# Start-up of the layer kernel: placement and load order of the first projection weights, an early activation-table load and PE warm-up matmuls

A Trainium2 kernel in raw Bass, reviewed for correctness before it was run.

## The reference

~~~python
import math
import jax, jax.numpy as jnp
from jax import lax
import numpy as np
D_MODEL = 1024
BATCH = 1
SEQ = 512
DEPTH = 2
CHUNK = 64
N_MIXERS = 3
Q_BLOCK = 128
EPS = 1e-6
ROPE_THETA = 10000.0
NEG = -1e30
H_A = 16
DH_A = 64
H_IDX = 8
D_IDX = 64
D_IDX_ROPE = 32
TOPK_MAX = 256
T5_BUCKETS = 32
T5_MAX_DIST = 128
A_IN = 3 * H_A * DH_A + H_IDX * D_IDX + D_IDX + H_IDX
H_B = 16
Q_LORA = 256
KV_LORA = 128
QK_NOPE = 64
QK_ROPE = 32
V_DIM = 64
B_DOWN = Q_LORA + KV_LORA + QK_ROPE
H_C = 16
DH_C = 64
LEFT_CHUNKS = 8
REL_MAX_PAST = 128
REL_SPAN = REL_MAX_PAST + CHUNK
D_FF = 2816
CONV_W = 3
N_A = (DEPTH + 2) // N_MIXERS
N_B = (DEPTH + 1) // N_MIXERS
N_C = DEPTH // N_MIXERS
kernel_name = 'hybrid_chunk_causal_dsa_mla_band_convffn'
def rms_norm(x, g):
    xf = x.astype(jnp.float32)
    y = xf * lax.rsqrt(jnp.mean(xf * xf, axis=-1, keepdims=True) + EPS)
    return (y * g.astype(jnp.float32)).astype(x.dtype)
def rope_tables(seq, dim, dtype):
    inv = 1.0 / (ROPE_THETA ** (jnp.arange(0, dim, 2, dtype=jnp.float32) / dim))
    ang = jnp.arange(seq, dtype=jnp.float32)[:, None] * inv[None, :]
    return jnp.cos(ang).astype(dtype), jnp.sin(ang).astype(dtype)
def rope_tail(x, n_rot, cos, sin):
    xp, xr = x[..., :-n_rot], x[..., -n_rot:]
    x1, x2 = jnp.split(xr, 2, axis=-1)
    rot = jnp.concatenate([x1 * cos - x2 * sin, x1 * sin + x2 * cos], axis=-1)
    return jnp.concatenate([xp, rot], axis=-1)
def t5_bucket(rel):
    nb = T5_BUCKETS // 2
    max_exact = nb // 2
    n = jnp.abs(rel)
    large = max_exact + (jnp.log(jnp.maximum(n, 1).astype(jnp.float32) / max_exact)
                         / math.log(T5_MAX_DIST / max_exact) * (nb - max_exact)).astype(jnp.int32)
    large = jnp.minimum(large, nb - 1)
    return jnp.where(rel > 0, nb, 0) + jnp.where(n < max_exact, n, large)
def chunk_limit(pos):
    return (pos // CHUNK + 1) * CHUNK
def mixer_a(h, w_in, q_g, k_g, kidx_g, w_out, t5_bias):
    B, S, _ = h.shape
    topk = min(TOPK_MAX, S // 4)
    hd = H_A * DH_A
    q, k, v, qi, ki, wi = jnp.split(
        h @ w_in, [hd, 2 * hd, 3 * hd, 3 * hd + H_IDX * D_IDX, 3 * hd + H_IDX * D_IDX + D_IDX], axis=-1)
    q = rms_norm(q.reshape(B, S, H_A, DH_A), q_g)
    k = rms_norm(k.reshape(B, S, H_A, DH_A), k_g)
    v = v.reshape(B, S, H_A, DH_A)
    cos, sin = rope_tables(S, D_IDX_ROPE, h.dtype)
    qi = rope_tail(qi.reshape(B, S, H_IDX, D_IDX), D_IDX_ROPE, cos[:, None, :], sin[:, None, :])
    ki = rope_tail(rms_norm(ki, kidx_g), D_IDX_ROPE, cos, sin)
    pos = jnp.arange(S, dtype=jnp.int32)
    gather = jax.vmap(lambda arr, ib: arr[ib])
    def block(i):
        t0 = i * Q_BLOCK
        qb = lax.dynamic_slice_in_dim(q, t0, Q_BLOCK, axis=1)
        qib = lax.dynamic_slice_in_dim(qi, t0, Q_BLOCK, axis=1)
        wib = lax.dynamic_slice_in_dim(wi, t0, Q_BLOCK, axis=1)
        tq = t0 + jnp.arange(Q_BLOCK, dtype=jnp.int32)
        lim = chunk_limit(tq)
        sc = jnp.einsum('bqhd,bsd->bqhs', qib, ki).astype(jnp.float32) * (D_IDX ** -0.5)
        score = jnp.einsum('bqhs,bqh->bqs', jax.nn.relu(sc), wib.astype(jnp.float32)) * (H_IDX ** -0.5)
        score = jnp.where((pos[None, :] < lim[:, None])[None], score, -jnp.inf)
        _, idx = lax.top_k(score, topk)
        valid = idx < lim[None, :, None]
        ks = gather(k, idx)
        vs = gather(v, idx)
        logits = jnp.einsum('bqhd,bqkhd->bhqk', qb, ks).astype(jnp.float32) * (DH_A ** -0.5)
        bias = t5_bias[t5_bucket(idx - tq[None, :, None])]
        logits = logits + jnp.transpose(bias, (0, 3, 1, 2)).astype(jnp.float32)
        logits = jnp.where(valid[:, None], logits, NEG)
        p = jax.nn.softmax(logits, axis=-1).astype(vs.dtype)
        return jnp.einsum('bhqk,bqkhd->bqhd', p, vs)
    out = lax.map(block, jnp.arange(S // Q_BLOCK))
    out = jnp.transpose(out, (1, 0, 2, 3, 4)).reshape(B, S, hd)
    return out @ w_out
def mixer_b(h, w_down, qa_g, kva_g, w_uq, w_ukv, q_g, k_g, w_out):
    B, S, _ = h.shape
    cq, ckv, kr = jnp.split(h @ w_down, [Q_LORA, Q_LORA + KV_LORA], axis=-1)
    q = (rms_norm(cq, qa_g) @ w_uq).reshape(B, S, H_B, QK_NOPE + QK_ROPE)
    kv = (rms_norm(ckv, kva_g) @ w_ukv).reshape(B, S, H_B, QK_NOPE + V_DIM)
    k_nope, v = kv[..., :QK_NOPE], kv[..., QK_NOPE:]
    k = jnp.concatenate([k_nope, jnp.broadcast_to(kr[:, :, None, :], (B, S, H_B, QK_ROPE))], axis=-1)
    cos, sin = rope_tables(S, QK_ROPE, h.dtype)
    q = rope_tail(rms_norm(q, q_g), QK_ROPE, cos[:, None, :], sin[:, None, :])
    k = rope_tail(rms_norm(k, k_g), QK_ROPE, cos[:, None, :], sin[:, None, :])
    pos = jnp.arange(S, dtype=jnp.int32)
    scale = (QK_NOPE + QK_ROPE) ** -0.5
    def block(i):
        t0 = i * Q_BLOCK
        qb = lax.dynamic_slice_in_dim(q, t0, Q_BLOCK, axis=1)
        lim = chunk_limit(t0 + jnp.arange(Q_BLOCK, dtype=jnp.int32))
        logits = jnp.einsum('bqhd,bshd->bhqs', qb, k).astype(jnp.float32) * scale
        logits = jnp.where((pos[None, :] < lim[:, None])[None, None], logits, NEG)
        p = jax.nn.softmax(logits, axis=-1).astype(v.dtype)
        return jnp.einsum('bhqs,bshd->bqhd', p, v)
    out = lax.map(block, jnp.arange(S // Q_BLOCK))
    out = jnp.transpose(out, (1, 0, 2, 3, 4)).reshape(B, S, H_B * V_DIM)
    return out @ w_out
def mixer_c(h, w_in, q_g, k_g, rel_bias, w_out):
    B, S, _ = h.shape
    q, k, v = jnp.split(h @ w_in, 3, axis=-1)
    q = rms_norm(q.reshape(B, S, H_C, DH_C), q_g)
    k = rms_norm(k.reshape(B, S, H_C, DH_C), k_g)
    v = v.reshape(B, S, H_C, DH_C)
    pad = LEFT_CHUNKS * CHUNK
    band = pad + CHUNK
    kp = jnp.pad(k, ((0, 0), (pad, 0), (0, 0), (0, 0)))
    vp = jnp.pad(v, ((0, 0), (pad, 0), (0, 0), (0, 0)))
    qi = jnp.arange(CHUNK, dtype=jnp.int32)
    kj = jnp.arange(band, dtype=jnp.int32)
    dist = qi[:, None] - kj[None, :] + pad
    bias = rel_bias[:, jnp.clip(dist, -(CHUNK - 1), REL_MAX_PAST) + CHUNK - 1].astype(jnp.float32)
    scale = DH_C ** -0.5
    def chunk(c):
        t0 = c * CHUNK
        qc = lax.dynamic_slice_in_dim(q, t0, CHUNK, axis=1)
        kc = lax.dynamic_slice_in_dim(kp, t0, band, axis=1)
        vc = lax.dynamic_slice_in_dim(vp, t0, band, axis=1)
        key_ok = (t0 - pad + kj) >= 0
        logits = jnp.einsum('bqhd,bkhd->bhqk', qc, kc).astype(jnp.float32) * scale + bias
        logits = jnp.where(key_ok[None, None, None, :], logits, NEG)
        p = jax.nn.softmax(logits, axis=-1).astype(vc.dtype)
        return jnp.einsum('bhqk,bkhd->bqhd', p, vc)
    out = lax.map(chunk, jnp.arange(S // CHUNK))
    out = jnp.transpose(out, (1, 0, 2, 3, 4)).reshape(B, S, H_C * DH_C)
    return out @ w_out
def conv_ffn(h, w_up, conv_w, conv_b, w_down):
    S = h.shape[1]
    u = h @ w_up
    up = jnp.pad(u, ((0, 0), (CONV_W - 1, 0), (0, 0)))
    u = conv_b + sum(conv_w[j] * up[:, j:j + S] for j in range(CONV_W))
    gate, val = jnp.split(u, 2, axis=-1)
    return (jax.nn.silu(gate) * val) @ w_down
def setup_inputs(seed: int = 0) -> dict:
    key = jax.random.key(seed)
    ks = iter(jax.random.split(key, 32))
    f32 = jnp.float32
    def dense(shape, fan_in):
        return jax.random.normal(next(ks), shape, f32) * fan_in ** -0.5
    def gain(shape):
        return 1.0 + 0.05 * jax.random.normal(next(ks), shape, f32)
    def small(shape, s):
        return s * jax.random.normal(next(ks), shape, f32)
    return {
        'x': jax.random.normal(next(ks), (BATCH, SEQ, D_MODEL), f32),
        'norm_mix': gain((DEPTH, D_MODEL)),
        'norm_ffn': gain((DEPTH, D_MODEL)),
        't5_bias': small((T5_BUCKETS, H_A), 0.5),
        'a_w_in': dense((N_A, D_MODEL, A_IN), D_MODEL),
        'a_q_norm': gain((N_A, DH_A)),
        'a_k_norm': gain((N_A, DH_A)),
        'a_kidx_norm': gain((N_A, D_IDX)),
        'a_w_out': dense((N_A, H_A * DH_A, D_MODEL), H_A * DH_A),
        'b_w_down': dense((N_B, D_MODEL, B_DOWN), D_MODEL),
        'b_q_a_norm': gain((N_B, Q_LORA)),
        'b_kv_a_norm': gain((N_B, KV_LORA)),
        'b_w_uq': dense((N_B, Q_LORA, H_B * (QK_NOPE + QK_ROPE)), Q_LORA),
        'b_w_ukv': dense((N_B, KV_LORA, H_B * (QK_NOPE + V_DIM)), KV_LORA),
        'b_q_norm': gain((N_B, QK_NOPE + QK_ROPE)),
        'b_k_norm': gain((N_B, QK_NOPE + QK_ROPE)),
        'b_w_out': dense((N_B, H_B * V_DIM, D_MODEL), H_B * V_DIM),
        'c_w_in': dense((N_C, D_MODEL, 3 * H_C * DH_C), D_MODEL),
        'c_q_norm': gain((N_C, DH_C)),
        'c_k_norm': gain((N_C, DH_C)),
        'c_rel_bias': small((N_C, H_C, REL_SPAN), 0.5),
        'c_w_out': dense((N_C, H_C * DH_C, D_MODEL), H_C * DH_C),
        'f_w_up': dense((DEPTH, D_MODEL, 2 * D_FF), D_MODEL),
        'f_conv_w': dense((DEPTH, CONV_W, 2 * D_FF), CONV_W),
        'f_conv_b': small((DEPTH, 2 * D_FF), 0.01),
        'f_w_down': dense((DEPTH, D_FF, D_MODEL), D_FF),
    }
def reference(x, norm_mix, norm_ffn, t5_bias,
              a_w_in, a_q_norm, a_k_norm, a_kidx_norm, a_w_out,
              b_w_down, b_q_a_norm, b_kv_a_norm, b_w_uq, b_w_ukv, b_q_norm, b_k_norm, b_w_out,
              c_w_in, c_q_norm, c_k_norm, c_rel_bias, c_w_out,
              f_w_up, f_conv_w, f_conv_b, f_w_down):
    for layer in range(DEPTH):
        h = rms_norm(x, norm_mix[layer])
        kind = layer % N_MIXERS
        j = layer // N_MIXERS
        if kind == 0:
            m = mixer_a(h, a_w_in[j], a_q_norm[j], a_k_norm[j], a_kidx_norm[j], a_w_out[j], t5_bias)
        elif kind == 1:
            m = mixer_b(h, b_w_down[j], b_q_a_norm[j], b_kv_a_norm[j], b_w_uq[j], b_w_ukv[j],
                        b_q_norm[j], b_k_norm[j], b_w_out[j])
        else:
            m = mixer_c(h, c_w_in[j], c_q_norm[j], c_k_norm[j], c_rel_bias[j], c_w_out[j])
        x = x + m
        x = x + conv_ffn(rms_norm(x, norm_ffn[layer]), f_w_up[layer], f_conv_w[layer],
                         f_conv_b[layer], f_w_down[layer])
    return x
_drawn_inputs = setup_inputs
def setup_inputs(seed=0):
    import zlib
    import numpy as np
    out = dict(_drawn_inputs(seed))
    spreads = {}
    factors = {'a_q_norm': 5.39,
     'a_k_norm': 5.29,
     'b_q_a_norm': 8.0,
     'b_kv_a_norm': 5.328,
     'b_q_norm': 8.0,
     'b_k_norm': 8.0,
     'f_conv_b': 5.37}
    for name, (base, spread) in spreads.items():
        noise = np.random.default_rng([zlib.crc32(name.encode()), seed]).standard_normal(out[name].shape)
        drawn = base * np.exp(spread * noise) if base else spread * noise
        out[name] = __import__('jax').numpy.asarray(drawn.astype(out[name].dtype))
    for name, factor in factors.items():
        out[name] = (out[name] * factor).astype(out[name].dtype)
    return out
~~~

## The kernel before

This version passed the check below.

Parts that the change does not touch are left out, as marked.

~~~python
from contextlib import ExitStack
import numpy as np
import concourse.bass as bass
from concourse import mybir
F32 = mybir.dt.float32
F32R = mybir.dt.float32r
BF16 = mybir.dt.bfloat16
ALU = mybir.AluOpType
ACT = mybir.ActivationFunctionType
AX = mybir.AxisListType.X
P = 128
S = 512
D = 1024
KD = D // P
T = S // P
CHUNK = 64
EPS = 1e-6
NEG = -1e30
SCORE_OUT = -3.0e38
SCORE_TAKEN = -3.3e38
SCORE_CUT = -3.2e38
BIG = 3.0e38
H = 16
DH = 64
PAIRS = H // 2
H_IDX = 8
D_IDX = 64
ROT = 32
HALF = ROT // 2
TOPK = min(256, S // 4)
A_QI = 3 * D
A_KI = A_QI + H_IDX * D_IDX
A_SMALL = D_IDX + H_IDX
A_IN = A_KI + A_SMALL
Q_LORA = 256
KV_LORA = 128
B_DOWN = Q_LORA + KV_LORA + ROT
DB = DH + ROT
QW = H * DB
FF = 2816
FT = FF // P
CT = 2 * FT
UP_STEPS = FT // 2
SLOT = 2048
BLOCK_N = [128 * (b + 1) for b in range(T)]
ROW = sum(BLOCK_N)
UNITS = 3 * PAIRS
U_PARTS = (((1, 0, 256), (0, 256, 128)), ((2, 0, 384),), ((3, 0, 512),))
U_COLS = (384, 384, 512)
U_MASK = (0, 384, 768)
MASK_AT = {1: 0, 0: 256, 2: 384, 3: 768}
MIX_AT = (((1, 0), (1, 1), (0, 0)), ((2, 0), (2, 1), (2, 2)), ((3, 0), (3, 1), (3, 2), (3, 3)))
V_KIDX = 36 + 4 * 2 * CT
V_LAT = V_KIDX + D_IDX + 2 * ROT
V_COLS = V_LAT + Q_LORA + KV_LORA
C_COLS = P + 2 * T * HALF
SUMS_BANK = (4, 0, 4, 0)
AHEAD = 5
G_MIX, G_FFN = 0, 16
G_AQ, G_AK, G_BQ, G_BK = 32, 33, 34, 35
G_COLS = 36
U_A = 0
U_AOUT = U_A + 16
U_UP = [U_AOUT + KD, 0]
U_DOWN = [U_UP[0] + 2 * UP_STEPS, 0]
U_B = U_DOWN[0] + FT
U_BOUT = U_B + 6
U_UP[1] = U_BOUT + KD
U_DOWN[1] = U_UP[1] + 2 * UP_STEPS
U_END = U_DOWN[1] + FT
A_CHUNKS = [(A_KI, A_SMALL, "ki"), (A_QI, 512, "qi"), (0, 512, "q"), (512, 512, "q"),
            (D, 512, "k"), (D + 512, 512, "k"), (2 * D, 512, "v"), (2 * D + 512, 512, "v")]
ROUNDS = TOPK // 8
POOL_LO = (U_A + 6, U_A + 16)
TOPK_BEFORE = {3: 4, 4: 8, 5: 8, 6: 9}
TOPK_AMONG = {3: 4, 4: 5, 5: 5, 6: 5}
QI_FROM = 1
assert sum(TOPK_BEFORE.values()) + sum(TOPK_AMONG.values()) == 3 * ROUNDS
ORDER = {0: tuple(range(KD)), 1: (4, 5, 6, 7, 0, 1, 2, 3), 2: (2, 3, 0, 1, 4, 5, 6, 7),
# ... lines 80 to 114 left out
def hybrid_layers_kernel(nc, xt, vectors, t5_bias, a_in_wide, a_in_small, a_w_out, b_w_down, b_w_uq,
                         b_w_ukv, b_w_out, f_up, f_w_down, constants, bucket_of, out):
    bias_rows = nc.dram_tensor("bias_rows", [H, 640], F32, kind="Internal").ap()
    bias_tiles = nc.dram_tensor("bias_tiles", [H, P, S], F32, kind="Internal").ap()
    with ExitStack() as ctx:
        def sb(name, shape, dt=F32, scope=ctx):
            return scope.enter_context(nc.sbuf_tensor(name, shape, dt))
        def sem(name):
            return ctx.enter_context(nc.semaphore(name))
# ... lines 124 to 192 left out
        ps = ctx.enter_context(nc.psum_tensor("ps", [P, 8, 512], F32))
# ... lines 194 to 213 left out
        SC_AT = {1: 0, 2: 256, 3: 640}
# ... lines 215 to 282 left out
        pb_lat = sem("pb_lat")
        pb_krot = sem("pb_krot")
        pb_cT, pb_chi, pb_clo = sem("pb_cT"), sem("pb_chi"), sem("pb_clo")
        m_mm = sem("m_mm")
        m_sq = sem("m_sq")
        m_red = sem("m_red")
        m_root = sem("m_root")
        kss_ok = sem("kss_ok")
        m_raw_act, m_raw_dve = sem("m_raw_act"), sem("m_raw_dve")
        m_rot = sem("m_rot")
        m_tok = sem("m_tok")
        m_tp = sem("m_tp")
        q_ev, v_ev = sem("q_ev"), sem("v_ev")
        k_ev_act, k_ev_dve = sem("k_ev_act"), sem("k_ev_dve")
        corner_ok = sem("corner_ok")
        a_out_v = a_w_out[0].rearrange("(k p) n -> k p n", p=P)
        b_out_v = b_w_out[0].rearrange("(k p) n -> k p n", p=P)
        b_uq_v = b_w_uq[0].rearrange("(k p) n -> k p n", p=P)
        down_v = [f_w_down[l].rearrange("(k p) n -> k p n", p=P) for l in range(2)]
        block = ctx.enter_context(nc.Block())
        @block.sync
        def _(sp):
            def load(u, src, dst=None, k=None):
                s = u % 2 if k is None else k
                if not isinstance(u, int) or u >= 2:
                    sp.wait_ge(w_lo_done, u - 1)
                sp.dma_start(dst if dst is not None else raw[:, s, :], src).then_inc(w_raw[s], 16)
            sp.dma_start(gain, vectors[:, 0:G_COLS]).then_inc(v_in, 16)
            sp.dma_start(xT[:, 0:2, :], xt[:, 0:2, :]).then_inc(x_in[0], 16)
            for s in range(2):
                load(U_A + s, a_in_small[s], raw[:, s, 0:4 * A_SMALL])
            sp.dma_start(bucket, bucket_of).then_inc(b_in, 16)
            sp.dma_start(t5, t5_bias).then_inc(b_in, 16)
            for j in range(1, 4):
                sp.dma_start(xT[:, 2 * j:2 * j + 2, :], xt[:, 2 * j:2 * j + 2, :]).then_inc(x_in[j], 16)
            sp.wait_ge(w_lo_done, U_A + 1)
            sp.dma_start(raw[:, 0, 0:D], a_in_wide[0, 0, :, 0:D]).then_inc(w_first, 16)
            sp.dma_start(raw[:, 0, D:SLOT], a_in_wide[0, 0, :, D:SLOT]).then_inc(w_raw[0], 16)
            sp.dma_start(vec[:, G_COLS:V_COLS], vectors[:, G_COLS:V_COLS]).then_inc(c_in, 16)
            sp.dma_start(con[:], constants).then_inc(c_in, 16)
            load(U_A + 3, a_in_wide[0, 1])
            for c in range(2, len(A_CHUNKS)):
                for s in range(2):
                    load(U_A + 2 * c + s, a_in_wide[c - 1, s])
                if c == 2:
                    sp.wait_ge(rows_sb, 2)
                    sp.dma_start(bias_rows, bias_sb).then_inc(bias_out, 16)
                if c == 3:
                    sp.wait_ge(bias_out, 16)
                    sp.dma_start(bias_tiles, bass.AP(bias_rows.tensor, P - 1, [[640, H], [-1, P], [1, S]]))\
                      .then_inc(bias_out, 16)
            for k in range(2):
                load(U_AOUT + k, a_out_v[k], raw[:, k, 0:D])
            def load_toep(i, e):
                sp.dma_start(toep[i % 2][e][:, :], bias_tiles[2 * i + e]).then_inc(toep_in[i % 2][e], 16)
            sp.wait_ge(bias_out, 32)
            sp.wait_ge(pa_half, len(A_CHUNKS))
            load_toep(0, 0)
            load_toep(0, 1)
            load_toep(1, 0)
            sp.wait_ge(pa_done, rows_done(len(A_CHUNKS) - 1, T - 1))
            load_toep(1, 1)
            for i in range(2, PAIRS):
                for e in range(2):
                    sp.wait_ge(l_ok[0], 6 * (i - 2) + 5 + e)
                    load_toep(i, e)
            for k in range(2, KD):
                load(U_AOUT + k, a_out_v[k], raw[:, k % 2, 0:D])
            def load_ffn(l):
                with sp.Fori(0, UP_STEPS) as i:
                    for s in range(2):
                        load(U_UP[l] + 2 * i + s, f_up[l, i, s], raw[:, s, :], s)
                with sp.Fori(0, FT // 2) as i:
                    for s in range(2):
                        load(U_DOWN[l] + 2 * i + s, down_v[l][2 * i + s], raw[:, s, 0:D], s)
            load_ffn(0)
            load(U_B, b_w_down[0].rearrange("p (a n) -> p a n", a=2),
                 raw[:, 0, :].rearrange("p (a n) -> p a n", a=2)[:, :, 0:2 * B_DOWN])
            load(U_B + 1, b_w_down[1], raw[:, 1, 0:4 * B_DOWN])
            for s in range(2):
                load(U_B + 2 + s, b_uq_v[s], raw[:, s, 0:QW])
            for s in range(2):
                load(U_B + 4 + s, b_w_ukv[0, :, s * D:(s + 1) * D], raw[:, s, 0:D])
            for k in range(KD):
                load(U_BOUT + k, b_out_v[k], raw[:, k % 2, 0:D])
            load_ffn(1)
            for k in range(KD):
                sp.wait_ge(x_new[4], k + 1)
                sp.dma_start(out[:, k, :], xT[:, k, :]).then_inc(out_sem, 16)
            sp.wait_ge(out_sem, 16 * KD)
        @block.gpsimd
        def _(pool):
            chain = Chain(pool, pool_seq)
            pool.memset(ones[:], 1.0).then_inc(zeroed, 1)
            pool.memset(eps[:], EPS).then_inc(zeroed, 1)
            chain.then_wait(pool.memset(corner[:], 0.0))
            pool.memset(corner[0:CHUNK, S - CHUNK:S], NEG).then_inc(corner_ok, 1)
            pool.wait_ge(v_in, 16)
            pool.wait_ge(c_in, 16 * 2)
            def rotate(lead, x1, x2, c, s, done):
                n = lead * HALF
# ... lines 384 to 388 left out
                chain.then_wait(pool.tensor_tensor(x2, x2, c, ALU.mult))
                chain.then_wait(pool.tensor_tensor(x1, x1, t1, ALU.subtract))
                ins = pool.tensor_tensor(x2, x2, t2, ALU.add)
                if done is None:
# ... lines 393 to 417 left out
            for u in range(POOL_LO[0], POOL_LO[1]):
                pool.wait_ge(w_hi_done, u + 1)
                pool.wait_ge(w_lo_done, u)
                s = u % 2
                pool.tensor_tensor(w_lo[:, s, :], raw[:, s, :], w_hi[:, s, :].bitcast(F32), ALU.subtract)\
                    .then_inc(w_lo_done, 1)
            for u in range(UNITS):
                normed(0, u)
# ... lines 426 to 446 left out
                normed(1, u)
        @block.scalar
        def _(sc):
            chain = Chain(sc, act_seq)
            def hi(u, free=None, n=None, k=None):
                s = u % 2 if k is None else k
                n = unit_words(u) if n is None else n
                sc.wait_ge(w_raw[s], 8 * (u - s) + 16)
                if free is not None:
                    sc.wait_ge(*free)
                sc.activation(w_hi[:, s, 0:n], raw[:, s, 0:n], ACT.Copy).then_inc(w_hi_done, 1)
            def features_hi(n, k, gain_at):
                if n == 0:
                    sc.wait_ge(x_in[k // 2], 16)
                else:
                    sc.wait_ge(x_new[n], ORDER[n].index(k) + 1)
                sc.activation(h_hi[:, k, :], xT[:, k, :], ACT.Identity,
                              scale=gain[:, gain_at + k:gain_at + k + 1]).then_inc(hi_ok[n], 1)
            def square_of(n, k):
                sc.activation(sq[:, k, :], xT[:, k, :], ACT.Square).then_inc(sq_ok, 1)
            def table(function):
                chain.then_wait(sc.activation(warm[:], eps[:], function))
            def root_of_mean(n):
                sc.wait_ge(zeroed, 2)
                sc.wait_ge(ss_ok, n + 1)
                sc.activation(std[:], ps[:, SUMS_BANK[n], 0:T], ACT.Sqrt, bias=eps[:, 0:1], scale=1.0 / D)\
                    .then_inc(std_ok, 1)
            sc.wait_ge(v_in, 16)
            for k in range(KD):
                features_hi(0, k, G_MIX)
                if k < 2:
                    hi(k)
            sc.wait_ge(rows_mm, 1)
            sc.activation(bias_sb[:, 0:512], ps[0:H, 5, :], ACT.Copy).then_inc(rows_sb, 1)
            sc.activation(bias_sb[:, 512:640], ps[0:H, 6, 0:128], ACT.Copy).then_inc(rows_sb, 1)
            for k in range(KD):
                square_of(0, k)
                if k == 1:
                    sc.wait_ge(w_first, 16)
                    sc.wait_ge(pa_half, 1)
                    sc.activation(w_hi[:, 0, 0:D], raw[:, 0, 0:D], ACT.Copy).then_inc(w_first_hi, 1)
                if k == 2:
                    sc.wait_ge(w_raw[0], 32)
                    sc.activation(w_hi[:, 0, D:SLOT], raw[:, 0, D:SLOT], ACT.Copy).then_inc(w_hi_done, 1)
                if k == 4:
                    sc.wait_ge(ki_mm, 1)
                    sc.activation(ki_feat, ps[0:A_SMALL, 7, :], ACT.Copy).then_inc(ki_out, 1)
            hi(3, (ki_mm, 1))
            sc.wait_ge(ki_mm, 2)
            sc.activation(ki_raw, ps[:, 7, :].rearrange("p (t n) -> p t n", t=T)[:, :, 0:A_SMALL],
                          ACT.Copy).then_inc(ki_out, 1)
            sqn = 0
            tpn = 0
            def square(t, n, c):
                nonlocal sqn
                sc.wait_ge(pa_done, rows_done(c, t))
                if sqn:
                    sc.wait_ge(pa_ss, sqn)
                sc.activation(a_sq[:, 0:n], ps[:, t, 0:n], ACT.Square,
                              scale=rstd[:, t:t + 1]).then_inc(pa_sq, 1)
                sqn += 1
                sc.wait_ge(pa_ss, sqn)
                sc.activation(hr[:, 0, 0:8], hs[:, 0, 0:8], ACT.Sqrt, bias=eps[:, 0:1],
                              scale=1.0 / DH).then_inc(pa_root, 1)
            def turned_out(kind, half, t):
                nonlocal tpn
                tpn += 1
                sc.wait_ge(tp_done, tpn)
                bank = ps[:, 4 + t, :].rearrange("p (h n) -> p h n", n=P)
                cols = slice(t * P, (t + 1) * P)
                if kind == "qi":
                    sc.activation(qiT[:, :, cols], bank, ACT.Copy).then_inc(tp_out, 1)
                elif kind == "ki":
                    sc.activation(kiT, ps[:, 4, :], ACT.Copy).then_inc(tp_out, 1)
                elif kind == "q":
                    sc.activation(qT[:, 4 * half:4 * half + 4, cols], bank, ACT.Identity,
                                  scale=q_scale[:, 0:1]).then_inc(tp_out, 1)
                else:
                    sc.activation(act[:, 8 + 4 * half:12 + 4 * half, cols], bank, ACT.Copy)\
                        .then_inc(tp_out, 1)
            def exps(n, u, e):
# ... lines 528 to 590 left out
            def pair_out(n, i):
                sc.wait_ge(o_ok[n], i + 1)
                sc.activation(act[:, i, :], ps[:, 7, :], ACT.Copy).then_inc(o_out[n], 1)
            def act_hi(n, kk, b, first):
                if not first:
                    sc.wait_ge(r_used[n], kk - 1)
                sc.activation(a_hi[:, b, :], act[:, kk, :], ACT.Copy).then_inc(r_hi[n], 1)
            def attention(n):
                for s in range(UNITS):
# ... lines 600 to 613 left out
            def onto_residual(n, u0, tiles, n_next, gain_at, nxt):
# ... lines 615 to 618 left out
                if n_next < 4:
                    half = unit_words(nxt) // 2
                    sc.wait_ge(w_raw[0], 8 * nxt + 16)
                    sc.activation(w_hi[:, 0, D:D + half], raw[:, 0, D:D + half], ACT.Copy).then_inc(w_hi_upper, 1)
                    order = ORDER[n_next]
                    for j, k in enumerate(order):
# ... lines 625 to 636 left out
            def feed_forward(l):
# ... lines 638 to 646 left out
                def step(i, first=False, last=False):
                    if first:
                        hi(U_UP[l] + 2, (f_done[l], 2))
                        sc.wait_ge(bc_ok, l + 1)
                        sc.activation(rbc[:], ps[:, 1, :], ACT.Copy).then_inc(rbc_ok, 1)
                    tap2(i, 0, first)
                    tap2(i, 1, first)
# ... lines 654 to 688 left out
            def latents_hi(t):
                sc.wait_ge(pb_cT, t + 1)
                bank, cols = ps[:, 4 + t, 0:3 * P].rearrange("p (j n) -> p j n", n=P), slice(t * P, (t + 1) * P)
                sc.activation(cq_hi[:, :, cols], bank[:, 0:2, :], ACT.Copy).then_inc(pb_chi, 1)
                sc.activation(ckv_hi[:, cols], bank[:, 2, :], ACT.Copy).then_inc(pb_chi, 1)
            latent_roots(0)
            latent_roots(1)
# ... lines 696 to 712 left out
            def heads_from_bank(g, c):
# ... lines 714 to 718 left out
                if g >= 4:
                    sc.activation(v[:, t, c * 256:(c + 1) * 256].rearrange("p (h d) -> p h d", d=DH),
                                  bank[:, :, DH:2 * DH], ACT.Copy).then_inc(v_ev, 1)
                if c < 2:
                    if g >= 3:
                        sc.wait_ge(m_tp, 4 * (g - 2))
                    tok = tok96[:, g % 3, :].rearrange("p (h d) -> p h d", d=DB)
                    sc.activation(tok[:, 4 * c:4 * c + 4, 0:w], bank[:, :, 0:w], ACT.Copy).then_inc(m_raw_act, 1)
                sc.activation(b_sq[:, c, 0:4 * w].rearrange("p (h d) -> p h d", d=w), bank[:, :, 0:w],
                              ACT.Square).then_inc(m_sq, 1)
# ... lines 729 to 734 left out
            for g in range(11):
                if g == 2:
                    sc.wait_ge(w_raw[0], 8 * (U_B + 4) + 16)
                    sc.activation(kv_hi[:], raw[:, 0, 0:D], ACT.Copy).then_inc(w_hi_done, 1)
                if g == 4:
                    hi(U_B + 5, (m_mm, 16))
# ... lines 741 to 763 left out
        def _(dve):
            chain = Chain(dve, dve_seq)
            def lo(u, n=None, k=None):
                if isinstance(u, int):
                    if POOL_LO[0] <= u < POOL_LO[1]:
                        return
                    if u == POOL_LO[1]:
                        dve.wait_ge(w_lo_done, u)
                s = u % 2 if k is None else k
                n = unit_words(u) if n is None else n
                dve.wait_ge(w_hi_done, u + 1)
                dve.tensor_tensor(w_lo[:, s, 0:n], raw[:, s, 0:n], w_hi[:, s, 0:n].bitcast(F32), ALU.subtract)\
                    .then_inc(w_lo_done, 1)
            def prepare_lo(n, k, gain_at):
                dve.wait_ge(hi_ok[n], ORDER[n].index(k) + 1)
                dve.scalar_tensor_tensor(h_lo[:, k, :], xT[:, k, :], gain[:, gain_at + k:gain_at + k + 1],
                                         h_hi[:, k, :].bitcast(F32), ALU.mult, ALU.subtract)\
                    .then_inc(lo_ok[n], 1)
            def total_squares(n):
                dve.wait_ge(sq_ok, KD * (n + 1))
                for m in (4, 2):
                    chain.then_wait(dve.tensor_tensor(sq[:, 0:m, :], sq[:, 0:m, :], sq[:, m:2 * m, :], ALU.add))
                dve.tensor_tensor(sq[:, 0, :], sq[:, 0, :], sq[:, 1, :], ALU.add).then_inc(sq_total, 1)
            def token_rstd(n):
                dve.wait_ge(std_ok, n + 1)
                dve.reciprocal(rstd[:], std[:]).then_inc(rstd_ok, 1)
                dve.wait_ge(rstd_ok, n + 1)
            dve.wait_ge(v_in, 16)
            chain.then_wait(dve.scalar_tensor_tensor(q_scale[:, 0:1], gain[:, G_AQ:G_AQ + 1], DH ** -0.5,
                                                     gain[:, G_AK:G_AK + 1], ALU.mult, ALU.mult))
            chain.then_wait(dve.memset(q_scale[:, 1:2], DB ** -0.5))
            chain.then_wait(dve.scalar_tensor_tensor(q_scale[0:DH, 1:2], gain[0:DH, G_BQ:G_BQ + 1], DB ** -0.5,
                                                     gain[0:DH, G_BK:G_BK + 1], ALU.mult, ALU.mult))
            for k in range(KD):
                prepare_lo(0, k, G_MIX)
                if k < 2:
                    lo(k)
            dve.wait_ge(w_first_hi, 1)
            dve.tensor_tensor(w_lo[:, 0, 0:D], raw[:, 0, 0:D], w_hi[:, 0, 0:D].bitcast(F32), ALU.subtract)\
                .then_inc(w_first_lo, 1)
            dve.wait_ge(w_hi_done, 3)
            dve.tensor_tensor(w_lo[:, 0, D:SLOT], raw[:, 0, D:SLOT], w_hi[:, 0, D:SLOT].bitcast(F32),
                              ALU.subtract).then_inc(w_lo_done, 1)
            lo(3)
            dve.wait_ge(c_in, 16 * 2)
            def head_factors():
                chain.then_wait(dve.reciprocal(hf[:, 0, 0:8], hr[:, 0, 0:8]))
            def rotate_queries(t):
                qv = qi_tok[0][:, t, :].rearrange("p (h d) -> p h d", d=D_IDX)
                x1, x2 = qv[:, :, 32:48], qv[:, :, 48:64]
                c = cos[:, t, :].unsqueeze(1).to_broadcast([P, H_IDX, HALF])
                s = sin[:, t, :].unsqueeze(1).to_broadcast([P, H_IDX, HALF])
                t1, t2 = (qi_tmp[:, j, :].rearrange("p (h f) -> p h f", f=HALF) for j in range(2))
                dve.tensor_tensor(t1, x2, s, ALU.mult)
                chain.then_wait(dve.tensor_tensor(t2, x1, s, ALU.mult))
                dve.tensor_tensor(x1, x1, c, ALU.mult)
                chain.then_wait(dve.tensor_tensor(x2, x2, c, ALU.mult))
                dve.tensor_tensor(x1, x1, t1, ALU.subtract).then_inc(qi_rot, 1)
                dve.tensor_tensor(x2, x2, t2, ALU.add).then_inc(qi_rot, 1)
                dve.wait_ge(qi_rot, 2 * (t + 1 - QI_FROM))
            def topk_round(r):
                b, q = 1 + r // ROUNDS, r % ROUNDS
                at, n = SC_AT[b], BLOCK_N[b]
                left = score[:, at:at + n] if q == 0 else work[:, at:at + n]
# ... lines 828 to 832 left out
            def logits(n, u):
                i, slot = u // 3, u % 4
                for e in range(2):
# ... lines 836 to 839 left out
                    for p, (b, at, w) in enumerate(U_PARTS[u % 3]):
                        dve.nop(nofuse=True)
                        ins = dve.tensor_tensor_reduce(probs[slot][:, e, at:at + w],
                                                       ps[:, score_bank(u, e), at:at + w], add[:, S - w:S],
# ... lines 844 to 945 left out
            def onto_residual(n, u0, tiles, n_next, gain_at, nxt):
# ... lines 947 to 951 left out
                if n_next < 4:
                    half = unit_words(nxt) // 2
                    dve.wait_ge(w_hi_upper, n + 1)
                    dve.tensor_tensor(w_lo[:, 0, D:D + half], raw[:, 0, D:D + half],
                                      w_hi[:, 0, D:D + half].bitcast(F32), ALU.subtract).then_inc(w_lo_upper, 1)
                for j, k in enumerate(order):
                    dve.wait_ge(r_done[n], j + 1)
                    dve.tensor_tensor(xT[:, k, :], xT[:, k, :], ps[:, k, :], ALU.add).then_inc(x_new[n_next], 1)
                    if n_next < 4 and 0 < j < KD - 1:
                        prepare_lo(n_next, order[j - 1], gain_at)
# ... lines 962 to 1030 left out
            def latents_normed(t):
# ... lines 1032 to 1034 left out
                for j, cols in enumerate((slice(0, Q_LORA), slice(Q_LORA, Q_LORA + KV_LORA))):
                    dve.scalar_tensor_tensor(lat[:, t, cols], lat[:, t, cols], small[:, t, 4 + j:5 + j],
                                             g_lat[:, cols], ALU.mult, ALU.mult).then_inc(pb_lat, 1)
            def latents_lo(t):
                bank, cols = ps[:, 4 + t, 0:3 * P].rearrange("p (j n) -> p j n", n=P), slice(t * P, (t + 1) * P)
                dve.wait_ge(pb_chi, 2 * t + 2)
                dve.tensor_tensor(cq_lo[:, :, cols], bank[:, 0:2, :], cq_hi[:, :, cols].bitcast(F32),
                                  ALU.subtract).then_inc(pb_clo, 1)
                dve.tensor_tensor(ckv_lo[:, cols], bank[:, 2, :], ckv_hi[:, cols].bitcast(F32),
                                  ALU.subtract).then_inc(pb_clo, 1)
            latents_raw(0)
            latents_raw(1)
# ... lines 1047 to 1080 left out
            for g in range(11):
                if g == 2:
                    dve.wait_ge(w_hi_done, U_B + 5)
                    dve.tensor_tensor(kv_lo[:], raw[:, 0, 0:D], kv_hi[:].bitcast(F32), ALU.subtract)\
                        .then_inc(w_lo_done, 1)
                if g >= 7:
                    t = g - 7
# ... lines 1088 to 1104 left out
                if g == 3:
                    lo(U_B + 5)
                if 1 <= g < 9 and g != 7:
                    normed_heads(g - 1)
            dve.wait_ge(corner_ok, 1)
            logits(1, 0)
            logits(1, 1)
            inverse_sums(1, 0)
            logits(1, 2)
            attention(1)
            onto_residual(2, U_BOUT, KD, 3, G_FFN + KD, U_UP[1])
            feed_forward(1)
            onto_residual(3, U_DOWN[1], FT, 4, 0, U_END)
        @block.tensor
        def _(pe):
            def token_sums(n):
                bank = SUMS_BANK[n]
                pe.wait_ge(zeroed, 2)
                if n:
                    pe.wait_ge(sq_total, n)
                else:
                    pe.wait_ge(sq_sum, KD - 1)
                pe.wait_ge(lo_ok[n], KD)
                for t in range(T):
                    ins = pe.matmul(ps[:, bank, t:t + 1], sq[:, 0, t * P:(t + 1) * P], ones[:, 0:1],
                                    start=True, stop=True)
                ins.then_inc(ss_ok, 1)
            pe.wait_ge(b_in, 16 * 2)
            pe.matmul(ps[0:H, 5, :], t5, bucket[:, 0:512], start=True, stop=True)
            pe.matmul(ps[0:H, 6, 0:128], t5, bucket[:, 512:640], start=True, stop=True).then_inc(rows_mm, 1)
            for k in range(KD):
                if k % 4 == 0:
                    pe.wait_ge(w_lo_done, k // 4 + 1)
                pe.wait_ge(lo_ok[0], k + 1)
                cols = slice((k % 4) * A_SMALL, (k % 4 + 1) * A_SMALL)
                ins = product3(pe, ps[0:A_SMALL, 7, :], w_hi[:, k // 4, cols], w_lo[:, k // 4, cols],
                               h_hi[:, k, :], h_lo[:, k, :], k == 0, k == KD - 1)
                if k == 3:
                    ins.then_inc(pa_half, 1)
            ins.then_inc(ki_mm, 1)
            def scores(n, u):
                i, j = u // 3, u % 3
                if u >= 2:
                    pe.wait_ge(l_ok[n], 2 * (u - 2) + 2)
                if n == 0:
                    if i == 0:
                        pe.wait_ge(keep_ok, 2 + j)
                    for e in range(2):
                        pe.matmul(ps[:, score_bank(u, e), 0:U_COLS[j]], ident16[:],
                                  mask[:, U_MASK[j]:U_MASK[j] + U_COLS[j]], start=True, stop=False)
                    for b, at, w in U_PARTS[j]:
                        for e in range(2):
                            part, rows = slice(e * DH, (e + 1) * DH), slice(b * P, (b + 1) * P)
                            ins = pe.matmul(ps[:, score_bank(u, e), at:at + w], qT[part, i, rows],
                                            act[part, 8 + i, 0:w], start=False,
                                            stop=at + w == U_COLS[j])
                            if at + w == U_COLS[j]:
                                ins.then_inc(s_ok[n], 1)
                else:
                    if j == 0 and i == 2:
                        pe.wait_ge(k_ev_act, 2 * T)
                    if j == 0 and i == 4:
                        pe.wait_ge(k_ev_dve, 2 * T)
                    for e in range(2):
                        for b, at, w in U_PARTS[j]:
                            ins = pe.matmul(ps[:, score_bank(u, e), at:at + w],
                                            qT[0:DB, 2 * i + e, b * P:(b + 1) * P],
                                            act[0:DB, 8 + 2 * i + e, 0:w], start=True, stop=True)
                        ins.then_inc(s_ok[n], 1)
            def rows(c, s, t, tiles):
                for kk in tiles:
                    k = 4 * s + kk
                    cols, tok = slice(kk * 512, (kk + 1) * 512), slice(t * P, (t + 1) * P)
                    ins = product3(pe, ps[:, t if c < 7 else 4 + t, :], h_hi[:, k, tok], h_lo[:, k, tok],
                                   w_hi[:, s, cols], w_lo[:, s, cols], k == 0, k == KD - 1)
                return ins
            def index_pair(p):
# ... lines 1182 to 1184 left out
                for n in (2 * p, 2 * p + 1):
                    h = n % H_IDX
                    r = D_IDX * (h % 2)
                    pe.matmul(ps[:, 4 + n % 4, 0:BLOCK_N[b]], qiT[r:r + D_IDX, h // 2, b * P:(b + 1) * P],
                              kiT[r:r + D_IDX, 0:BLOCK_N[b]], start=True, stop=True).then_inc(ix_mm, 1)
            for c, (c0, n, kind) in list(enumerate(A_CHUNKS))[1:]:
                for s in range(2):
                    split = c == 1 and s == 0
                    if split:
                        pe.wait_ge(w_first_lo, 1)
                        for t in token_tiles(kind):
                            rows(c, s, t, (0, 1))
                    pe.wait_ge(w_lo_done, U_A + 2 * c + s + 1)
                    if c == 3 and s == 0:
                        pe.wait_ge(tp_out, T + 1 - QI_FROM)
# ... lines 1200 to 1204 left out
                    for t in range(T):
# ... lines 1206 to 1223 left out
                        elif t == T - 1:
                            ins.then_inc(pa_half, 1)
                        if c == 1 and s == 0 and t == 0:
                            pe.wait_ge(ki_out, 1)
                            pe.wait_ge(c_in, 16 * 2)
                            for j in range(T):
                                ins = pe.transpose(ps[:, 7, j * P:j * P + A_SMALL],
# ... lines 1231 to 1297 left out
            def early_rows(n, b):
                if b == 0:
                    pe.wait_ge(l_ok[n // 2], 2 * UNITS)
                pe.wait_ge(w_lo_done, (U_AOUT, U_BOUT)[n // 2] + b + 1)
                pe.wait_ge(r_lo[n], b + 1)
                for d in range(4):
# ... lines 1304 to 1316 left out
            def onto_residual(n, u0, tiles):
                def rows(i, first=False):
                    for b in range(2):
                        pe.wait_ge(w_lo_done, u0 + 2 * i + b + 1)
                        pe.wait_ge(r_lo[n], 2 * i + b + 1)
                        for d in range(KD) if n % 2 or not first else (4, 5, 6, 7):
# ... lines 1323 to 1332 left out
                with pe.Fori(1, tiles // 2 - 1) as i:
                    rows(i)
                pe.wait_ge(w_lo_done, u0 + tiles - 1)
                pe.wait_ge(r_lo[n], tiles - 1)
                for d in ORDER[n + 1][:AHEAD]:
                    tile_product(d, 0, False, False)
                pe.wait_ge(w_lo_done, u0 + tiles)
                pe.wait_ge(r_lo[n], tiles)
                for j, d in enumerate(ORDER[n + 1]):
                    if j >= AHEAD:
                        tile_product(d, 0, False, False)
                    tile_product(d, 1, False, True).then_inc(r_done[n], 1)
            def feed_forward(l):
                n = 2 * l + 1
# ... lines 1347 to 1353 left out
                def channels(i, q, first, between=None):
                    s, part = q // 2, q % 2
                    if part == 0:
                        pe.wait_ge(w_lo_done, U_UP[l] + 2 * i + s + 1)
                    if not first:
                        pe.wait_ge(f_in[l], 4 * i + q - 3)
# ... lines 1360 to 1367 left out
                for j, k in enumerate(ORDER[n]):
                    if j == 4:
                        pe.wait_ge(w_lo_done, U_UP[l] + 1)
                    pe.wait_ge(lo_ok[n], j + 1)
                    for q in range(2):
# ... lines 1373 to 1393 left out
            for j in range(4):
                if j == 2:
                    pe.wait_ge(w_lo_done, U_B + 1)
                for t in (2, 3, 0, 1):
                    pe.wait_ge(lo_ok[2], max(j + 1, ORDER[2].index(t)))
                    ins = down(j, t)
            ins.then_inc(pb_half, 1)
            pe.wait_ge(w_lo_done, U_B + 2)
            for t in range(T):
                for k in range(4, KD):
# ... lines 1404 to 1415 left out
            def heads(g):
                tok = slice((g % 4) * P, (g % 4 + 1) * P)
                pe.wait_ge(pb_clo, 2 * (g % 4 + 1))
                for k in range(2 if g < 4 else 1):
                    if g == 0:
                        if k == 1:
                            turn_latents(1)
                        pe.wait_ge(w_lo_done, U_B + 3 + k)
                    for c in range(4):
                        if g == 0 and k == 0:
# ... lines 1426 to 1438 left out
                        else:
                            if g == 4:
                                pe.wait_ge(w_lo_done, U_B + 5 + c // 2)
                            cols = slice((c % 2) * 512, (c % 2 + 1) * 512)
                            u_hi, u_lo = (kv_hi, kv_lo) if c < 2 else (w_hi[:, 1, :], w_lo[:, 1, :])
# ... lines 1444 to 1483 left out
            onto_residual(3, U_DOWN[1], FT)
def product3(pe, dst, s_hi, s_lo, m_hi, m_lo, start, stop):
    pe.matmul(dst, s_hi, m_hi, start=start, stop=False)
    pe.matmul(dst, s_hi, m_lo, start=False, stop=False)
    return pe.matmul(dst, s_lo, m_hi, start=False, stop=stop)
def shape_tables():
# ... lines 1490 to 1499 left out
    return np.concatenate([np.eye(P, dtype=f)] + turn, axis=1), one_hot
def columns(*vectors):
    return np.concatenate([np.asarray(v).reshape(-1, P).T for v in vectors], axis=1)
def kernel(**inputs):
# ... lines 1504 to 1515 left out
    arrays = {
        "xt": a["x"][0].T.reshape(KD, P, S).transpose(1, 0, 2),
        "vectors": np.concatenate([columns(
            a["norm_mix"], a["norm_ffn"], np.tile(a["a_q_norm"][0], 2), np.tile(a["a_k_norm"][0], 2),
# ... lines 1520 to 1533 left out
    for name in arrays:
        arrays[name] = np.ascontiguousarray(arrays[name])
        aps[name] = nc.dram_tensor(f"in_{name}", arrays[name].shape, F32, kind="ExternalInput").ap()
    aps["out"] = nc.dram_tensor("out_y", (P, KD, S), F32, kind="ExternalOutput").ap()
# ... lines 1538 to 1542 left out
~~~

## The change

The change shortens the kernel's opening. Both small index-key weight units now share raw slot 1, so slot 0 is free at once and the first wide weight unit can be loaded and split without waiting for the index-key product. The scalar engine loads its activation table while the first DMAs are in flight. Fourteen matmuls on the ones tile keep the PE busy until its real inputs arrive.

~~~diff
--- before.py
+++ after.py
@@ -31,8 +31,10 @@
 A_QI = 3 * D
 A_KI = A_QI + H_IDX * D_IDX
 A_SMALL = D_IDX + H_IDX
 A_IN = A_KI + A_SMALL
+KI_WORDS = 4 * A_SMALL
+AWAKE = 14
 Q_LORA = 256
 KV_LORA = 128
 B_DOWN = Q_LORA + KV_LORA + ROT
 DB = DH + ROT
@@ -306,22 +308,21 @@
                 s = u % 2 if k is None else k
                 if not isinstance(u, int) or u >= 2:
                     sp.wait_ge(w_lo_done, u - 1)
                 sp.dma_start(dst if dst is not None else raw[:, s, :], src).then_inc(w_raw[s], 16)
+            sp.dma_start(xT[:, 0:2, :], xt[:, 0:2, :]).then_inc(x_in[0], 16)
             sp.dma_start(gain, vectors[:, 0:G_COLS]).then_inc(v_in, 16)
-            sp.dma_start(xT[:, 0:2, :], xt[:, 0:2, :]).then_inc(x_in[0], 16)
             for s in range(2):
-                load(U_A + s, a_in_small[s], raw[:, s, 0:4 * A_SMALL])
+                load(U_A + s, a_in_small[s], raw[:, 1, s * KI_WORDS:(s + 1) * KI_WORDS])
             sp.dma_start(bucket, bucket_of).then_inc(b_in, 16)
             sp.dma_start(t5, t5_bias).then_inc(b_in, 16)
             for j in range(1, 4):
                 sp.dma_start(xT[:, 2 * j:2 * j + 2, :], xt[:, 2 * j:2 * j + 2, :]).then_inc(x_in[j], 16)
-            sp.wait_ge(w_lo_done, U_A + 1)
             sp.dma_start(raw[:, 0, 0:D], a_in_wide[0, 0, :, 0:D]).then_inc(w_first, 16)
             sp.dma_start(raw[:, 0, D:SLOT], a_in_wide[0, 0, :, D:SLOT]).then_inc(w_raw[0], 16)
-            sp.dma_start(vec[:, G_COLS:V_COLS], vectors[:, G_COLS:V_COLS]).then_inc(c_in, 16)
             sp.dma_start(con[:], constants).then_inc(c_in, 16)
             load(U_A + 3, a_in_wide[0, 1])
+            sp.dma_start(vec[:, G_COLS:V_COLS], vectors[:, G_COLS:V_COLS]).then_inc(c_in, 16)
             for c in range(2, len(A_CHUNKS)):
                 for s in range(2):
                     load(U_A + 2 * c + s, a_in_wide[c - 1, s])
                 if c == 2:
@@ -470,23 +471,25 @@
                 sc.wait_ge(zeroed, 2)
                 sc.wait_ge(ss_ok, n + 1)
                 sc.activation(std[:], ps[:, SUMS_BANK[n], 0:T], ACT.Sqrt, bias=eps[:, 0:1], scale=1.0 / D)\
                     .then_inc(std_ok, 1)
+            sc.wait_ge(zeroed, 2)
+            table(ACT.Identity)
             sc.wait_ge(v_in, 16)
             for k in range(KD):
                 features_hi(0, k, G_MIX)
                 if k < 2:
-                    hi(k)
+                    words = slice(k * KI_WORDS, (k + 1) * KI_WORDS)
+                    sc.wait_ge(w_raw[k], 16)
+                    sc.activation(w_hi[:, 1, words], raw[:, 1, words], ACT.Copy).then_inc(w_hi_done, 1)
+            sc.wait_ge(w_first, 16)
+            sc.activation(w_hi[:, 0, 0:D], raw[:, 0, 0:D], ACT.Copy).then_inc(w_first_hi, 1)
             sc.wait_ge(rows_mm, 1)
             sc.activation(bias_sb[:, 0:512], ps[0:H, 5, :], ACT.Copy).then_inc(rows_sb, 1)
             sc.activation(bias_sb[:, 512:640], ps[0:H, 6, 0:128], ACT.Copy).then_inc(rows_sb, 1)
             for k in range(KD):
                 square_of(0, k)
                 if k == 1:
-                    sc.wait_ge(w_first, 16)
-                    sc.wait_ge(pa_half, 1)
-                    sc.activation(w_hi[:, 0, 0:D], raw[:, 0, 0:D], ACT.Copy).then_inc(w_first_hi, 1)
-                if k == 2:
                     sc.wait_ge(w_raw[0], 32)
                     sc.activation(w_hi[:, 0, D:SLOT], raw[:, 0, D:SLOT], ACT.Copy).then_inc(w_hi_done, 1)
                 if k == 4:
                     sc.wait_ge(ki_mm, 1)
@@ -796,9 +799,12 @@
                                                      gain[0:DH, G_BK:G_BK + 1], ALU.mult, ALU.mult))
             for k in range(KD):
                 prepare_lo(0, k, G_MIX)
                 if k < 2:
-                    lo(k)
+                    words = slice(k * KI_WORDS, (k + 1) * KI_WORDS)
+                    dve.wait_ge(w_hi_done, k + 1)
+                    dve.tensor_tensor(w_lo[:, 1, words], raw[:, 1, words], w_hi[:, 1, words].bitcast(F32),
+                                      ALU.subtract).then_inc(w_lo_done, 1)
             dve.wait_ge(w_first_hi, 1)
             dve.tensor_tensor(w_lo[:, 0, 0:D], raw[:, 0, 0:D], w_hi[:, 0, 0:D].bitcast(F32), ALU.subtract)\
                 .then_inc(w_first_lo, 1)
             dve.wait_ge(w_hi_done, 3)
@@ -1128,17 +1134,20 @@
                 for t in range(T):
                     ins = pe.matmul(ps[:, bank, t:t + 1], sq[:, 0, t * P:(t + 1) * P], ones[:, 0:1],
                                     start=True, stop=True)
                 ins.then_inc(ss_ok, 1)
+            pe.wait_ge(zeroed, 1)
+            for _ in range(AWAKE):
+                pe.matmul(ps[:, 6, P:2 * P], ones[:], ones[:], start=True, stop=True)
             pe.wait_ge(b_in, 16 * 2)
             pe.matmul(ps[0:H, 5, :], t5, bucket[:, 0:512], start=True, stop=True)
             pe.matmul(ps[0:H, 6, 0:128], t5, bucket[:, 512:640], start=True, stop=True).then_inc(rows_mm, 1)
             for k in range(KD):
                 if k % 4 == 0:
                     pe.wait_ge(w_lo_done, k // 4 + 1)
                 pe.wait_ge(lo_ok[0], k + 1)
-                cols = slice((k % 4) * A_SMALL, (k % 4 + 1) * A_SMALL)
-                ins = product3(pe, ps[0:A_SMALL, 7, :], w_hi[:, k // 4, cols], w_lo[:, k // 4, cols],
+                cols = slice(k * A_SMALL, (k + 1) * A_SMALL)
+                ins = product3(pe, ps[0:A_SMALL, 7, :], w_hi[:, 1, cols], w_lo[:, 1, cols],
                                h_hi[:, k, :], h_lo[:, k, :], k == 0, k == KD - 1)
                 if k == 3:
                     ins.then_inc(pa_half, 1)
             ins.then_inc(ki_mm, 1)
~~~

## The check

The check is the build for the chip, then a run in the instruction-level simulator with its race detector on. The run must end, and the outputs must be finite and agree with the reference within bounds. The ways it can end:

A. it passes
B. a data race: two accesses to the same memory (SBUF, PSUM or DRAM) that nothing orders, a PSUM bank conflict among them
C. a semaphore race: a wait that different increments can meet, or an increment or clear that is not ordered with a wait and can change what the wait sees
D. deadlock or hang: instructions wait on each other for ever, whether the build finds the cycle, the simulator stops, or the run times out
E. NaN or inf turns up in an output or on the way
F. wrong values: finite, but they differ from the reference by more than the check allows
G. a read of memory that was never written or still holds another tile's data, or an access out of bounds
H. the build refuses the kernel: no space, an operand or instruction that the hardware rules do not allow, or a check of the builder such as low-precision accumulation
I. the chip stops the program with an error

## The review, before the run

**Slot 1 (`raw`, `w_hi`, `w_lo`).** Units 0 and 1 occupy words 0:288 and 288:576, since `KI_WORDS` is 4·72.
- PE reads `k * A_SMALL` for k = 0..7, which covers 0:576. It waits `w_lo_done` for 1 and then 2, so the indices match.
- The slot is refilled by `load(U_A + 3, ...)`, which waits `w_lo_done` ≥ 2. Both subtractions have then read `raw`.
- `hi(3, (ki_mm, 1))` overwrites `w_hi` only after the last index-key product. `lo(3)` follows it through `w_hi_done` ≥ 4. Safe.

**Slot 0.** Nothing uses it before the wide unit, so dropping `pa_half` before the `w_hi[:, 0, 0:D]` copy is sound. DVE follows through `w_first_hi`, and PE through `w_first_lo` and `w_lo_done`. The next load into slot 0 (u = 4) waits `w_lo_done` ≥ 3. Safe for data.

**Counts.** `w_hi_done` runs 1, 2, 3 (upper half of the wide unit), 4 (unit 3). `w_lo_done` does the same. `w_raw[0]` ends at 32 before unit 4 expects 48. `pa_half` is still incremented by PE, so SP's later wait on 8 is unaffected.

**Order of `w_raw[0]`: the doubtful place.** Two DMAs increment it early. The first is `load(U_A + 0, ...)`, where `load` skips its wait because u < 2. The second is `sp.dma_start(raw[:, 0, D:SLOT], ...).then_inc(w_raw[0], 16)`.
- Before, `sp.wait_ge(w_lo_done, U_A + 1)` stood between them. That count comes from DVE, after ACT's copy, after ACT's wait of 16. The second DMA could not be issued until the first wait had been met.
- The change deletes that line. From the first load to the second increment SP now executes only `dma_start` calls, so both transfers can be in flight together.
- ACT then runs `sc.wait_ge(w_raw[k], 16)` with k = 0 and reads `raw[:, 1, 0:288]`.
- The Trainium skill's page on DMA bandwidth and descriptors says up to 16 engines post their increments independently. It also says that two DMAs in flight on one semaphore can satisfy the first threshold with the second's early increments. Being on one issuing queue does not order completions.
- As an example, 10 increments from the small load plus 6 from the wide load make 16 while part of the small unit is still missing.

In the code shown, intermediate waits elsewhere avoid this. `x_in[j]` has one semaphore per transfer, `w_first` is separate, and `bias_out` is waited on before its second DMA. `b_in` and `c_in` are waited on only at their totals. The later wait `w_raw[0]` ≥ 32 is sound because it needs both transfers. `w_raw[1]` keeps its ordering because unit 3 waits on `w_lo_done`.

**PE warm-up.** `zeroed` ≥ 1 is met by the `ones` memset, the first of two in-order Pool increments. The output is bank 6, columns 128:256. ACT's read of bank 6 comes after `rows_mm`, issued later on the same engine, and each matmul uses `start=True`. Nothing shown consumes the dummy values. The shape of `ones` is not shown. The output needs 128 columns, a small risk of a build refusal.

**ACT table call.** It waits `zeroed` ≥ 2, so `eps` is written. `warm` is scratch, and the chain keeps its own count.

**Deadlock.** ACT now waits `w_first` before `rows_mm`. SP issues that DMA with no wait before it. The second `c_in` transfer now follows unit 3's wait on `w_lo_done` ≥ 2, which needs `zeroed`, `v_in`, `x_in` and `w_raw`. No cycle.

**Numerics.** The same split products are summed in the same order.

The least trusted place is ACT's wait of 16 on `w_raw[0]`. Simulated values would probably be right because the small load was issued first, but the race detector should object to the ambiguous count.

Chances: A 18%, B 6%, C 68%, D 1%, E 0.5%, F 1%, G 1%, H 4%, I 0.5%.

Forecast: C

## The result

The version failed with a semaphore race.

~~~text
SemaphoreRace: Activation (I-729) waits for semaphore $100 w_raw0 >= 16, which can be met by SP (I-54) (incremented it to 16) and also by SP (I-62) (incremented it to 32): on hardware the wait may pass after either.
~~~

## The repair

A later version passed the same check. Against the failing version:

~~~diff
--- before.py
+++ after.py
@@ -312,18 +312,19 @@
             sp.dma_start(xT[:, 0:2, :], xt[:, 0:2, :]).then_inc(x_in[0], 16)
             sp.dma_start(gain, vectors[:, 0:G_COLS]).then_inc(v_in, 16)
             for s in range(2):
                 load(U_A + s, a_in_small[s], raw[:, 1, s * KI_WORDS:(s + 1) * KI_WORDS])
             sp.dma_start(bucket, bucket_of).then_inc(b_in, 16)
             sp.dma_start(t5, t5_bias).then_inc(b_in, 16)
             for j in range(1, 4):
                 sp.dma_start(xT[:, 2 * j:2 * j + 2, :], xt[:, 2 * j:2 * j + 2, :]).then_inc(x_in[j], 16)
             sp.dma_start(raw[:, 0, 0:D], a_in_wide[0, 0, :, 0:D]).then_inc(w_first, 16)
+            sp.wait_ge(w_hi_done, U_A + 1)
             sp.dma_start(raw[:, 0, D:SLOT], a_in_wide[0, 0, :, D:SLOT]).then_inc(w_raw[0], 16)
             sp.dma_start(con[:], constants).then_inc(c_in, 16)
             load(U_A + 3, a_in_wide[0, 1])
             sp.dma_start(vec[:, G_COLS:V_COLS], vectors[:, G_COLS:V_COLS]).then_inc(c_in, 16)
             for c in range(2, len(A_CHUNKS)):
                 for s in range(2):
                     load(U_A + 2 * c + s, a_in_wide[c - 1, s])
                 if c == 2:
                     sp.wait_ge(rows_sb, 2)
~~~

## Why

**The fault.** Two early transfers on the SP queue raise `w_raw[0]`, and nothing orders the second after the wait meant for the first.

- The first is `load(U_A + s, a_in_small[s], ...)` with s = 0. In `load`, the test `u >= 2` is false, so no wait precedes it. It takes the count from 0 to 16.
- The second is `sp.dma_start(raw[:, 0, D:SLOT], a_in_wide[0, 0, :, D:SLOT]).then_inc(w_raw[0], 16)`. It takes the count from 16 to 32.

The reader is ACT. On the trip k = 0 it runs `sc.wait_ge(w_raw[k], 16)` and copies `raw[:, 1, words]` into `w_hi`. The wait is meant to say that the first small unit has landed.

In the passing version `sp.wait_ge(w_lo_done, U_A + 1)` stood between the two transfers. That count comes from DVE's first subtraction, which follows ACT's first copy, which follows ACT's wait of 16. SP therefore could not raise the count a second time until that wait had been met.

With both small units in slot 1, the wait was no longer needed to keep slot 0 free, and the change deleted it. It had a second effect, which was to separate the two uses of `w_raw[0]`.

After the deletion SP issues, from the first small load through the upper half of the wide unit, nine transfers in a row with no wait: the two small units, `bucket`, `t5`, three `xT` parts, the lower half of the wide unit and its upper half. The upper half is eight places after the first small load. That agrees with I-54 and I-62 in the message.

The count may thus reach 16 through a mixture of the two transfers' increments. For example, ten from the small load and six from the upper half make 16 while part of the small unit is missing. The message states the same ambiguity: the wait "may pass after either".

**The repair.** It adds one line, `sp.wait_ge(w_hi_done, U_A + 1)`, directly before the second transfer. `U_A` is 0, so it waits for 1.

The first increment of `w_hi_done` is on ACT's copy of the first small unit, which comes after ACT's wait of 16 in ACT's own order. The chain is: first load lands, ACT's wait passes, ACT copies, SP proceeds, second transfer starts. When ACT waits for 16, only the first transfer can have contributed.

This is a cure rather than a silencing, because the second transfer is not issued until the first threshold has been consumed. It adds no cycle: ACT's first copy needs `zeroed`, which Pool raises before any wait of its own, and `v_in`, `x_in[0]` and `w_raw[0]`, whose transfers all come earlier on SP.

The line stands after the `w_first` transfer, so the lower half of the wide unit is still issued without waiting. `w_hi_done` is also reached earlier than the old `w_lo_done`, since DVE's subtraction is no longer in the path.

The repair has no other changed line. The shared slot 1, the early `table(ACT.Identity)`, the `AWAKE` matmuls and the reordered constant loads all stand in the version that passed, so none of them fails this check.

**Not settled.** The failing run shows the ambiguity, not a wrong value. Giving the upper half its own semaphore would also separate the two counts, with the later wait and counts adjusted; not run. No timings are shown, so what the change gains is unknown.

## On a chip

It could do harm on a chip: ACT could copy part of the first small unit before it has landed, and the index-key weights' high part would be wrong. This rests on the Trainium skill's page on DMA bandwidth and descriptors, which reports stale reads on trn2 when two DMAs in flight shared one semaphore. How often it would happen here, with seven other transfers issued between the two, is not shown.

## The review in hindsight

The forecast was right, and for the right reason. The deciding step was to ask what else the deleted `sp.wait_ge(w_lo_done, U_A + 1)` had been ordering, after finding that slot 0 no longer needed it. The review listed both increments of `w_raw[0]`, noted that `load` skips its wait for u < 2, and followed the old chain from DVE back to ACT's wait. It named the instruction that the tool then named.

The review also separated this case from neighbours that look alike. `b_in` and `c_in` take two transfers each but are awaited only at their totals, and the second use of `w_raw[1]` still sits behind a `w_lo_done` wait.

Its small reserve about the shape of `ones` as a 128-column operand is answered by the repaired version, which keeps those matmuls and passes.

## What to carry to other kernels

Before deleting a wait because its buffer is no longer reused, list every semaphore incremented after it and check whether an earlier, smaller threshold on the same semaphore still needs that wait. When two DMAs raise one semaphore, check that every wait on it is for the total, or that the second DMA is held back until a wait for the first threshold has passed. Issuing both from one queue does not order their completions. This repair holds the second back with a wait on the consumer's own progress, placed just before the second transfer so that the transfers ahead of it still start early.
